# A change to a kernel

A Trainium2 kernel in raw Bass. Each change is traced through the code before it is run; then its result is given, and at the end why.

## The inputs

From the reference program:

~~~python
D_MODEL = 1024
BATCH = 1
SEQ = 1024
DEPTH = 2
N_META = 16
HEAD_DIM = 64
N_HEADS = D_MODEL // HEAD_DIM
N_A_LAYERS = DEPTH // 2
N_B_LAYERS = DEPTH - N_A_LAYERS
DECAY_LORA = 64
ICLR_LORA = 64
VRES_LORA = 32
Q_BLOCK = 128
NORM_EPS = 1e-6
GN_EPS = 64e-5
A_IN_WIDTH = 4 * D_MODEL + DECAY_LORA + ICLR_LORA
kernel_name = "yoco_rwkv7_fox_hybrid"
_drawn_inputs = setup_inputs
def setup_inputs(seed: int = 0) -> dict:
    key = jax.random.key(seed)
    ks = iter(jax.random.split(key, 40))
    D, H, NA, NB = D_MODEL, N_HEADS, N_A_LAYERS, N_B_LAYERS
    def nrm(shape, scale):
        return scale * jax.random.normal(next(ks), shape, jnp.float32)
    def unif(shape):
        return jax.random.uniform(next(ks), shape, jnp.float32, 0.05, 0.95)
    return {
        "x": nrm((BATCH, SEQ, D), 1.0),
        "meta_tokens": nrm((N_META, D), 1.0),
        "a_norm": 1.0 + nrm((NA, D), 0.1),
        "a_w_in": nrm((NA, D, A_IN_WIDTH), D ** -0.5),
        "a_shift_mu": unif((NA, A_IN_WIDTH)),
        "a_vres_down": nrm((NA - 1, D, VRES_LORA), D ** -0.5),
        "a_vres_mu": unif((NA - 1, VRES_LORA)),
        "a_vres_up": nrm((NA - 1, VRES_LORA, D), VRES_LORA ** -0.5),
        "a_vres_bias": 0.5 + nrm((NA - 1, D), 0.1),
        "a_decay_up": nrm((NA, DECAY_LORA, D), 0.5 * DECAY_LORA ** -0.5),
        "a_decay_bias": -0.5 + nrm((NA, D), 0.5),
        "a_iclr_up": nrm((NA, ICLR_LORA, D), ICLR_LORA ** -0.5),
        "a_iclr_bias": nrm((NA, D), 0.1),
        "a_k_k": 0.85 + nrm((NA, D), 0.05),
        "a_k_a": 1.0 + nrm((NA, D), 0.05),
        "a_r_k": nrm((NA, D), 0.1),
        "a_gn_w": 1.0 + nrm((NA, D), 0.1),
        "a_gn_b": nrm((NA, D), 0.02),
        "a_w_out": nrm((NA, D, D), 0.5 * D ** -0.5),
        "kv_norm": 1.0 + nrm((D,), 0.1),
        "kv_w": nrm((D, 2 * D + H), D ** -0.5),
        "kv_f_bias": 3.0 + nrm((H,), 0.5),
        "k_norm": 1.0 + nrm((HEAD_DIM,), 0.1),
        "b_norm": 1.0 + nrm((NB, D), 0.1),
        "b_w_in": nrm((NB, D, 2 * D), D ** -0.5),
        "b_q_norm": 1.0 + nrm((NB, HEAD_DIM), 0.1),
        "b_w_out": nrm((NB, D, D), 0.5 * D ** -0.5),
    }
def setup_inputs(seed=0):
    import zlib
    import numpy as np
    out = dict(_drawn_inputs(seed))
    spreads = {}
    factors = {'meta_tokens': 3.75,
     'a_decay_up': 3.6,
     'a_iclr_bias': 5.31,
     'a_k_k': 8.0,
     'a_k_a': 4.152,
     'a_gn_b': 8.0,
     'kv_norm': 4.775,
     'kv_f_bias': 2.835,
     'k_norm': 8.0,
     'b_norm': 4.862,
     'b_q_norm': 7.581}
    for name, (base, spread) in spreads.items():
        noise = np.random.default_rng([zlib.crc32(name.encode()), seed]).standard_normal(out[name].shape)
        drawn = base * np.exp(spread * noise) if base else spread * noise
        out[name] = __import__('jax').numpy.asarray(drawn.astype(out[name].dtype))
    for name, factor in factors.items():
        out[name] = (out[name] * factor).astype(out[name].dtype)
    return out
~~~

## The kernel

This version passes the check below. Parts that the changes do not touch are left out, as marked.

~~~python
from contextlib import ExitStack
import numpy as np
import concourse.bass as bass
from concourse import mybir
F32 = mybir.dt.float32
F32R = mybir.dt.float32r
BF16 = mybir.dt.bfloat16
ALU = mybir.AluOpType
ACT = mybir.ActivationFunctionType
AX = mybir.AxisListType
P = 128
D = 1024
SEQ = 1024
META = 16
T = SEQ + META
HD = 64
H = D // HD
KO = D // P
SEG = 348
TP = 3 * SEG
CH = 64
NT = 9
# ... lines 23 to 32 left out
SCALE = HD ** -0.5
(Q_MUR, Q_MUK, Q_MUV, Q_MUZ, Q_DB, Q_IB, Q_KK, Q_KA, Q_RK, Q_GW, Q_GB,
 Q_NR, Q_NK, Q_NV, Q_NZ, Q_HDB, Q_HIB, Q_NKA) = range(18)
NQ = 18
ROW_LORA, ROW_AN, ROW_KVN, ROW_BN, ROW_KN, ROW_QN, NROWS = 88, 89, 97, 105, 113, 114, 115
C_LORA = NQ * KO
C_AN, C_KVN, C_BN, C_KN, C_QN, C_NLORA = (C_LORA + 1, C_LORA + 9, C_LORA + 17, C_LORA + 25,
                                          C_LORA + 26, C_LORA + 27)
NCOLS = C_LORA + 28
class Signals:
# ... lines 43 to 48 stand in the diff
        self.up_loaded = sem("up_loaded")
        self.w_loaded0 = sem("w_loaded0")
        self.w_loaded1 = sem("w_loaded1")
# ... lines 52 to 55 left out
        self.proj_done = sem("proj_done")
# ... lines 57 to 63 stand in the diff
        self.x_evac = sem("x_evac")
        self.xt_stored = sem("xt_stored")
        self.h_sq = sem("h_sq")
        self.h_sumsq = sem("h_sumsq")
        self.h_ln = sem("h_ln")
        self.h_rstd = sem("h_rstd")
        self.xn_mul = sem("xn_mul")
        self.x_hi = sem("x_hi")
        self.x_lo = sem("x_lo")
# ... lines 73 to 131 left out
        self.s_done = sem("s_done")
# ... lines 133 to 139 stand in the diff
        self.gn_rstd = sem("gn_rstd")
# ... lines 141 to 198 left out
def build(nc, x, meta, rows, w_in, up, w_out, kv_w, f_bias, b_w_in, b_w_out, ident_d, masks_d, levels_d,
          causal_d, out):
    ctx = ExitStack()
    with ctx:
# ... lines 203 to 209 stand in the diff
        X_DONE, X_COPIED = (S.x_done0, S.x_done1), (S.x_copied0, S.x_copied1)
        H_LOADED, C_ROWS = (S.h_loaded0, S.h_loaded1), (S.c_rows0, S.c_rows1)
        xt_scr = nc.dram_tensor("xt_scr", (P, KO * TP), F32, kind="Internal").ap()
        oa_scr = nc.dram_tensor("oa_scr", (KO, P, TP), F32, kind="Internal").ap()
        ob_scr = nc.dram_tensor("ob_scr", (KO, P, SEQ), F32, kind="Internal").ap()
        c_scr = nc.dram_tensor("c_scr", (H, 2, TP), F32, kind="Internal").ap()
        ident = sb("ident", [P, P])
# ... lines 217 to 220 left out
        all_ones = sb("all_ones", [P, P])
# ... lines 222 to 225 left out
        params = sb("params", [P, NCOLS])
# ... lines 227 to 229 left out
        EPS_RMS, EPS_GN, LN_BACK = (cst[:, i:i + 1] for i in range(3))
        xh = sb("xh", [P, KO, TP], F32R)
        xl = sb("xl", [P, KO, TP], F32R)
        wr = sb("wr", [P, 2, KO, P])
        wh = sb("wh", [P, 4, KO, P], F32R)
        wl = sb("wl", [P, 4, KO, P], F32R)
        gp = sb("gp", [P, 2])
        ARENA = 24288
        with nc.sbuf_tensor("arena", [P, ARENA], F32) as arena:
# ... lines 239 to 248 left out
        ps = ctx.enter_context(nc.psum_tensor("ps", [P, 8, 512], F32))
        at = [0]
        def carve(n):
            at[0] += n
            assert at[0] <= ARENA, at[0]
            return arena[:, at[0] - n:at[0]]
# ... lines 255 to 257 left out
            return arena_b[:, at[0] - n:at[0]]
# ... lines 259 to 265 stand in the diff
        SEG_T = [(0, META + 2 * P)] + [(META + i * P, META + (i + 2) * P) for i in (2, 4, 6)]
        NSEG, SW = len(SEG_T), META + 2 * P
        reset = [carve(SW), carve(2 * P)]
        ar = carve(2 * NT * P).rearrange("p (a t) -> p a t", a=2)
        b_t, k_t, v_t = carve(3 * P), carve(3 * P), carve(3 * P)
# ... lines 271 to 307 left out
        G = [ps[:, 0:3, 0:SEG], ps[:, 3:6, 0:SEG]]
# ... lines 309 to 311 left out
        def param(c, n=1):
            return params[:, c:c + n]
        def q(i):
            return pp[:, i:i + 1]
        def f32(a):
# ... lines 317 to 322 stand in the diff
        N_B = N_F + 1
# ... lines 324 to 333 left out
        KSEG = [(t, i, 512 * i, min(512 * i + 512, META + (t + 1) * P)) for t in range(KO)
# ... lines 335 to 481 left out
        def _(sp_):
            sync = sp_
            for dst, src in ((ident[:, :], ident_d), (masks[:, :], masks_d), (levels[:, :], levels_d),
                             (causal_f, causal_d), (fb_in[0:H, :], f_bias)):
# ... lines 486 to 495 stand in the diff
                    if not isinstance(wait, int):
                        sync.sem_inc(S.w_asked, 1)
                sync.dma_start(wr[:, slot, :, 0:src.shape[2]], src).then_inc(W_LOADED[slot], 16)
# ... lines 499 to 510 left out
            sync.wait_ge(S.b_tilde, NSEG * KO)
# ... lines 512 to 518 stand in the diff
                    load_w(n, wo[:, :, (k - 1) * P:k * P], n % 2, n)
            for m in range(KO):
                if m >= 2:
                    sync.wait_ge(XT_LOADED[m % 2], 16 * (m // 2))
                sync.dma_start(h_t[:, m, :], xt_scr[:, m * TP:(m + 1) * TP]).then_inc(XT_LOADED[m % 2], 16)
# ... lines 524 to 533 left out
            sync.wait_ge(S.stacked, 10 * KO)
# ... lines 535 to 541 stand in the diff
                if m >= 2:
                    sync.wait_ge(S.fin_sum, m - 1)
                sync.dma_start(hres[m % 2], xt_scr[:, m * TP + META:m * TP + T]).then_inc(H_LOADED[m % 2], 16)
# ... lines 545 to 557 left out
        def _(pool):
            pool.memset(f32(ones_r[:, :]), 1.0).then_inc(S.setup_pool, 1)
            pool.memset(head_ones[:, :], 0.0).then_inc(S.setup_pool, 1)
            pool.wait_ge(S.setup_pool, 2)
            for e in range(2):
# ... lines 563 to 571 stand in the diff
                                   param(gain, KO).unsqueeze(2).to_broadcast([P, KO, width]),
                                   ALU.mult).then_inc(S.w_scaled, 1)
            def round_pool(p, s_, steps):
                F, n3 = NSEG * p + s_ + 1, NSEG * p + s_ - 3
                s1 = (s_ + 1) % NSEG
                t0, t1 = SEG_T[s1]
                n = t1 - t0
                dst = slice(3 * P - n, 3 * P)
                for st_ in steps:
# ... lines 581 to 583 left out
                    if kind == "decay":
                        pool.wait_ge(S.cumlog, F + 1)
                        pool.tensor_tensor(lw[:, 0:n], cum[:, 0:n], lw[:, 0:n], ALU.subtract).then_inc(S.cum_before, 1)
                    elif kind == "kraw":
# ... lines 588 to 590 left out
                        pool.tensor_tensor(kr[:, 0:n], kr[:, 0:n], mix[:, 0:n], ALU.mult).then_inc(S.k_new, 1)
# ... lines 592 to 596 left out
                    elif kind == "anorm":
                        pool.wait_ge(S.kk_norm, F + 1)
                        pool.wait_ge(S.kk_sumsq, F + 1)
                        pool.tensor_tensor(sq[:, 0:n], kk[:, 0:n], aa[:, 0:n], ALU.mult).then_inc(S.kk_a, 1)
                        pool.wait_ge(S.kk_a, F + 1)
                        pool.tensor_tensor(b_t[:, dst], sq[:, 0:n], cum[:, 0:n], ALU.mult).then_inc(S.b_tilde, 1)
                    elif kind == "split":
                        j, half = st_[1:]
# ... lines 605 to 613 left out
                    elif kind == "gn3":
# ... lines 615 to 618 left out
                            pool.sem_inc(S.out_free, 1)
# ... lines 620 to 626 stand in the diff
            round_pool(0, 0, round_order(0, True, False, False, True, False, False))
# ... lines 628 to 644 left out
            pool.dma_start(xt_scr, h_t.rearrange("p k t -> p (k t)")).then_inc(S.h_stored, 16)
# ... lines 646 to 651 left out
            pool.dma_start(c_scr[:, 0, :], f32(chi[0:H, :])).then_inc(S.c_stored, 16)
# ... lines 653 to 659 stand in the diff
                    pool.memset(f32(a[EXTRA, :]), 1.0).then_inc(S.setup_bp, 1)
# ... lines 661 to 682 left out
            pool.wait_ge(W_LOADED[N_BO % 2], 16 * (N_BO // 2 + 1))
# ... lines 684 to 689 left out
        def _(act):
            def split_hi(slot, loaded, scaled, hi_free, width=P, slot_hi=None):
                if scaled is None:
                    act.wait_ge(W_LOADED[slot], loaded)
                else:
                    act.wait_ge(S.w_scaled, scaled)
# ... lines 696 to 717 stand in the diff
                if after is not None:
                    act.wait_ge(S.proj_done, after)
# ... lines 720 to 731 stand in the diff
            act.wait_ge(S.shifted, 1)
            act.activation(lo[0:LORA, :], lo[0:LORA, :], ACT.Tanh).then_inc(S.lora_tanh, 1)
            def split_row(r, k):
                act.wait_ge(O_LOADED[k % 2], 16 * (KO // 2 * (r // 2) + k // 2 + 1))
                src = osq[k % 2] if r == 1 else obq[k % 2]
                act.activation(xh[:, k, 0:src.shape[1]], src, ACT.Copy).then_inc(S.x_hi, 1)
            def round_act_a(p, s_, steps):
# ... lines 739 to 745 left out
                t0, t1 = SEG_T[s1]
# ... lines 747 to 758 left out
                for st_ in steps:
# ... lines 760 to 861 left out
                    elif kind == "mm":
# ... lines 863 to 868 left out
                        act.activation(y_t[:, m0:m0 + 2 * P].rearrange("p (j c t) -> p j c t", j=2, c=2), got[:, :, :, 2, :],
                                       ACT.Copy).then_inc(S.y0_ready, 1)
                    elif kind == "gn1":
# ... lines 872 to 875 left out
                        act.activation(gsq[:, 0:g1 - g0], y_t[:, g0:g1], ACT.Square).then_inc(S.gn_sq, 1)
            act.sem_inc(S.gn_ln, 1)
# ... lines 878 to 884 stand in the diff
# ... lines 885 to 890 left out
            for s_ in range(3):
# ... lines 892 to 898 stand in the diff
            round_act_a(KO, 2, round_order(2, False, False, False, False, False))
            split_row(1, KO - 1)
            for m in range(KO):
                n = N_AO + m + 2
                if m < KO - 2:
                    split_hi(n % 2, 16 * (n // 2 + 1), None, n - 1)
# ... lines 905 to 907 left out
                act.activation(sq2[m % 2] if m else rstd, h_t[:, m, :], ACT.Square).then_inc(S.h_sq, 1)
# ... lines 909 to 915 stand in the diff
                act.activation(wh[:, (N_B + j) % 2, :, :], wr[:, (N_B + j) % 2, :, :], ACT.Copy).then_inc(S.w_hi, 1)
            def round_act(p, steps, c_next):
                first = p < 0
                for st_ in steps:
                    kind = st_[0]
                    if kind == "wsplit":
                        if p == KO - 1:
                            act.wait_ge(W_LOADED[(N_BO + 1) % 2], 16 * ((N_BO + 1) // 2 + 1))
# ... lines 924 to 932 left out
                    elif kind == "proj":
                        j, i, half = st_[1:]
# ... lines 935 to 956 left out
                    elif kind == "sumsq":
# ... lines 958 to 963 left out
                        act.activation(brs[:, i * SEG:(i + 1) * SEG], ps[:, B_G[local % 2], 0:SEG], ACT.Ln,
                                       scale=1.0 / HD, bias=EPS_RMS).then_inc(S.b_evac, 1)
# ... lines 966 to 1034 left out
                    elif kind == "scores":
                        e, g = st_[1:]
                        for i, w in enumerate(GROUPS[g]):
                            n_k, q0, n_q, _, _ = unit(w)
# ... lines 1039 to 1042 left out
                            act.activation(pt[n_ % 4][0:n_k, 0:n_q], ps[0:n_k, B_ST[i], 0:n_q], ACT.Exp,
                                           scale=SCALE).then_inc(S.p_exp, 1)
                    elif kind == "weighted":
# ... lines 1046 to 1048 left out
                        if kt == 4 * qb_ + 4:
# ... lines 1050 to 1055 left out
                            act.activation(den[b, c], ps[o, B_PV[qb_], :], ACT.Copy).then_inc(S.pv_read, 1)
# ... lines 1057 to 1065 left out
            for m in range(KO):
# ... lines 1067 to 1072 left out
                act.activation(fo[m % 2].rearrange("p (b t) c -> p b (t c)", b=2), ps[:, 4 + 2 * (m % 2):6 + 2 * (m % 2), :],
                               ACT.Copy).then_inc(S.fin_evac, 1)
        @block.vector
        def _(dve):
            def split_lo(slot, n, width=P, raw=None):
# ... lines 1078 to 1099 stand in the diff
            dve.wait_ge(S.consts_loaded, 80)
            dve.tensor_copy(causal[:, :], causal_f).then_inc(S.setup_dve, 1)
# ... lines 1102 to 1117 stand in the diff
                .then_inc(S.param_derived, 1)
            dve.tensor_scalar(param(Q_HDB * KO, 2 * KO), param(Q_DB * KO, 2 * KO), 0.5, None, ALU.mult)\
                .then_inc(S.param_derived, 1)
            dve.tensor_scalar(param(Q_NKA * KO, KO), param(Q_KA * KO, KO), -1.0, 1.0, ALU.mult, ALU.add)\
                .then_inc(S.param_derived, 1)
            dve.tensor_scalar(param(C_NLORA), param(C_LORA), -1.0, 1.0, ALU.mult, ALU.add)\
# ... lines 1124 to 1131 stand in the diff
                dve.memset(a, 1.0).then_inc(S.setup_dve, 1)
            dve.wait_ge(S.setup_dve, 11)
            dve.memset(reset[0][:, 0:1], 0.0).then_inc(S.setup_dve, 1)
            dve.memset(reset[0][:, META::CH], 0.0).then_inc(S.setup_dve, 1)
            dve.memset(reset[1][:, ::CH], 0.0).then_inc(S.setup_dve, 1)
            dve.memset(ar[:, :, 0:OFF], 0.0).then_inc(S.setup_dve, 1)
            for a in (b_t, k_t, v_t):
                dve.memset(a[:, 0:OFF], 0.0).then_inc(S.setup_dve, 1)
            dve.memset(mut_lo[:, 0:1], 0.0).then_inc(S.setup_dve, 1)
# ... lines 1141 to 1150 stand in the diff
                k = slice(4 * half, 4 * half + 4)
                if half:
# ... lines 1153 to 1158 left out
            for j in range(2):
                for half in range(2):
                    split_lo_a(0, j, half)
            dve.wait_ge(S.mu_done, 1)
# ... lines 1163 to 1169 stand in the diff
            def round_dve_a(p, s_, steps):
# ... lines 1171 to 1176 left out
                t0, t1 = SEG_T[s1]
# ... lines 1178 to 1180 left out
                def shift(out_, j, keep):
                    dve.wait_ge(S.mu_done, 4 * F + j + 2)
                    c = slice(2, n + 2) if s1 else slice(0, n)
                    dve.scalar_tensor_tensor(out_, ps[:, B_GA[(0, 1, 0, 0)[j]], c], q(keep), mut[j][:, c],
                                             ALU.mult, ALU.add).then_inc(S.shifted, 1)
# ... lines 1186 to 1347 left out
            dve.wait_ge(S.b_tilde, NSEG * KO)
# ... lines 1349 to 1355 stand in the diff
            round_dve_a(KO, 2, round_order(2, False, False, False, False, False))
            split_row(1, KO - 1)
            for m in range(KO):
                dve.wait_ge(S.proj_done, AFTER_A + N_AO + m + 1)
                dve.wait_ge(XT_LOADED[m % 2], 16 * (m // 2 + 1))
                dve.scalar_tensor_tensor(seg3(h_t[:, m, :]), GO[(N_AO + m) % 2], 0.5, seg3(h_t[:, m, :]), ALU.mult,
                                         ALU.add)\
                    .then_inc(S.res_added, 1)
# ... lines 1364 to 1377 stand in the diff
            dve.memset(vflat[0][:, :, HD:], 1.0).then_inc(S.setup_b, 1)
# ... lines 1379 to 1383 left out
            def round_dve(p, steps):
                for st_ in steps:
# ... lines 1386 to 1393 left out
                    elif kind == "proj":
                        j, i, half = st_[1:]
# ... lines 1396 to 1487 left out
        def _(pe):
            def products(group, slot, width=P, segs=3, seg=SEG, channels=range(KO)):
                for c in range(segs):
                    acc = group[0:width, c, 0:seg]
                    t = slice(c * seg, (c + 1) * seg)
                    for k in channels:
                        pe.matmul(acc, wh[:, slot, k, 0:width], xh[:, k, t], start=(k == 0), stop=False)
                        pe.matmul(acc, wl[:, slot, k, 0:width], xh[:, k, t], start=False, stop=False)
                        mm = pe.matmul(acc, wh[:, slot, k, 0:width], xl[:, k, t], start=False, stop=(k == KO - 1))
                return mm
            def over(group, lhs, src):
# ... lines 1499 to 1535 stand in the diff
                early, late = (p, s_), unit_back(p, s_, 1)
# ... lines 1537 to 1542 left out
                t0, t1 = SEG_T[s1]
# ... lines 1544 to 1556 left out
                for st_ in steps:
# ... lines 1558 to 1595 left out
                    elif kind == "amat":
# ... lines 1597 to 1605 left out
                        for a, src in enumerate((b_t, k_t)):
                            for i, (j, u) in enumerate(these):
                                for c, hc in enumerate(HALVES):
                                    l0, c0 = local_cols(u).start + c * CH, u * P + c * CH
                                    o = slice((4 * i + 2 * a) * CH, (4 * i + 2 * a + 2) * CH)
                                    for e in range(2):
                                        mm = pe.matmul(ps[hc, B_M[e], o], src[head(e), l0:l0 + CH],
                                                       ar[head(e), :, c0:c0 + CH], start=True, stop=True,
                                                       skip_group_check=True)
# ... lines 1615 to 1696 left out
                    elif kind == "wu":
# ... lines 1698 to 1702 left out
                        for x, j, e in blocks(su)[::-1]:
                            for hc in HALVES:
# ... lines 1705 to 1708 left out
                                else:
                                    mm = pe.matmul(ps[hc, B_R[1], x * P:(x + 1) * P], xs[hc, 0, x, :],
                                                   rows_l[hc, j, R_A:R_Q + 1:R_Q, head(e)], start=True, stop=True,
                                                   skip_group_check=True)
                        mm.then_inc(S.wu_done, 1)
                    elif kind == "mm":
# ... lines 1715 to 1721 left out
                        if su == 0:
                            h1 = HALVES[1]
                            for e in range(2):
# ... lines 1725 to 1727 left out
                                for a, pairs in enumerate((y0, n_0)):
                                    o = slice(META_AT + a * CH, META_AT + (a + 1) * CH)
                                    for i, (lhs, rhs) in enumerate(pairs):
                                        pe.matmul(ps[head(e), B_P, o], lhs, rhs, start=(i == 0), stop=(i == 1),
                                                  skip_group_check=True)
# ... lines 1733 to 1768 left out
                    elif kind == "y":
# ... lines 1770 to 1773 left out
                        for i in range(4):
                            c0 = (2 * u_ + 1) * P + i * CH
                            for e in range(2):
                                mm = pe.matmul(ps[head(e), B_SY, Y_AT + i * CH:Y_AT + (i + 1) * CH],
                                               st[head(e), (4 * u_ + i) % 8, :], ar[head(e), 1, c0:c0 + CH], start=True,
                                               stop=True, skip_group_check=True)
                        mm.then_inc(S.y_done, 1)
                    elif kind == "ao":
                        m, k = st_[1:]
                        if k == 0 and m == 0:
# ... lines 1784 to 1790 stand in the diff
                        pe.wait_ge(S.gn_sq, n2 + 1)
# ... lines 1792 to 1808 left out
# ... lines 1809 to 1815 stand in the diff
# ... lines 1816 to 1819 left out
                products(GO[n % 2], n % 2).then_inc(S.proj_done, 1)
            pe.wait_ge(S.res_added, KO)
# ... lines 1822 to 1830 stand in the diff
                for i in range(3):
                    t = slice(i * SEG, (i + 1) * SEG)
                    pe.matmul(G[0][:, i, :], wh[:, N_B % 2, k, :], xh[:, k, t], start=(k == 0), stop=False)
                    pe.matmul(G[0][:, i, :], wl[:, N_B % 2, k, :], xh[:, k, t], start=False, stop=False)
# ... lines 1835 to 1837 left out
            def round_pe(p, steps):
                first = p < 0
                for st_ in steps:
# ... lines 1841 to 1849 left out
                    if kind == "proj":
# ... lines 1851 to 1854 left out
                        half = st_[3]
# ... lines 1856 to 1876 left out
                    elif kind == "smax":
# ... lines 1878 to 1880 left out
                        t, _, k0, k1 = KSEG[i]
# ... lines 1882 to 1925 left out
                    elif kind == "weighted":
                        e, g = st_[1:]
                        for w in GROUPS[g]:
                            qb_, kt = UNITS[w]
                            n_k, q0, n_q, _, _ = unit(w)
# ... lines 1931 to 1937 left out
                            pe.matmul(ps[:, B_PV[qb_], q0 - 512 * qb_:512], vflat[e][0:n_k, kt, :],
                                      pt[n_ % 4][0:n_k, 0:n_q], start=(kt == 0), stop=(kt == 4 * qb_ + 4),
                                      skip_group_check=True).then_inc(S.pv_done, 1)
# ... lines 1941 to 1946 left out
            def back(m):
# ... lines 1948 to 1950 left out
                for t in range(KO):
                    mm = pe.transpose(ps[:, 4 + 2 * (m % 2) + t // 4, (t % 4) * P:(t % 4 + 1) * P],
                                      fin[m % 2][:, t * P:(t + 1) * P], ident[:, :])
                mm.then_inc(S.fin_tr, 1)
            def bank_pair(m):
# ... lines 1956 to 1962 stand in the diff
                        mm.then_inc(S.proj_done, 1)
            back(0)
            for m in range(2, KO):
                pe.wait_ge(S.w_lo, N_BO + m + 2)
                pe.wait_ge(S.fin_sum, m - 1)
                products(bank_pair(m), (N_BO + m) % 2, P, 2, 512).then_inc(S.proj_done, 1)
                back(m - 1)
            back(KO - 1)
def kernel(**inputs):
# ... lines 1972 to 1990 left out
    ident = np.eye(P, dtype=np.float32)
# ... lines 1992 to 2010 left out
~~~

## The check

Each version is built for the chip and then run in the instruction-level simulator with its race detector on. The run must end, and the outputs must be finite and agree with the reference within bounds. A version can fail by a data race, a semaphore race, a deadlock, NaN or inf, wrong values, a read of memory that it has not written, or a refusal by the build. The simulator fills memory that was never written with NaN and refuses most reads of bytes that still belong to an earlier tile.

## Change 1, to the kernel above

~~~diff
--- before.py
+++ after.py
@@ -43,6 +43,8 @@
     def __init__(self, sem):
         self.x_loaded0 = sem("x_loaded0")
         self.x_loaded1 = sem("x_loaded1")
+        self.x_loaded2 = sem("x_loaded2")
+        self.x_loaded3 = sem("x_loaded3")
         self.rows_loaded = sem("rows_loaded")
         self.w_asked = sem("w_asked")
         self.consts_loaded = sem("consts_loaded")
@@ -57,7 +59,6 @@
         self.param_tr = sem("param_tr")
         self.param_copied = sem("param_copied")
         self.param_derived = sem("param_derived")
-        self.pads_zero = sem("pads_zero")
         self.setup_dve = sem("setup_dve")
         self.setup_pool = sem("setup_pool")
         self.x_tr = sem("x_tr")
@@ -133,7 +134,7 @@
         self.s_ready = sem("s_ready")
         self.y_done = sem("y_done")
         self.y_added = sem("y_added")
-        self.centred = sem("centred")
+        self.x_diag = sem("x_diag")
         self.gn_sq = sem("gn_sq")
         self.gn_var = sem("gn_var")
         self.gn_ln = sem("gn_ln")
@@ -203,7 +204,8 @@
         def sb(name, shape, dt=F32):
             return ctx.enter_context(nc.sbuf_tensor(name, shape, dt))
         S = Signals(lambda name: ctx.enter_context(nc.semaphore(name)))
-        X_LOADED, W_LOADED = (S.x_loaded0, S.x_loaded1), (S.w_loaded0, S.w_loaded1)
+        X_LOADED = (S.x_loaded0, S.x_loaded1, S.x_loaded2, S.x_loaded3)
+        W_LOADED = (S.w_loaded0, S.w_loaded1)
         O_LOADED, FIN_STORED = (S.o_loaded0, S.o_loaded1), (S.fin_stored0, S.fin_stored1)
         XT_LOADED = (S.xt_loaded0, S.xt_loaded1)
         P_DONE, P_MASKED = (S.p_done0, S.p_done1), (S.p_masked0, S.p_masked1)
@@ -259,7 +261,9 @@
         h_t = carve(KO * TP).rearrange("p (k t) -> p k t", k=KO)
         sq2 = [carve(TP), carve(TP)]
         rstd = carve(TP)
-        xrow = [carve(D), carve(D)]
+        xrow = [carve(D) for _ in range(NT)]
+        dump, row_stat = carve(D), carve(NT)
+        diag = [carve(P) for _ in range(NT)]
         prow = carve(P)
         causal_f = carve(2 * P)
         at[0] = 0
@@ -317,6 +321,12 @@
             return a.bitcast(F32)
         TILE_TOK = [META] + [P] * KO
         TILE_AT = [0] + [META + P * i for i in range(KO)]
+        STATS = ((0, 4), (4, NT))
+        PARTS_X = [(0, 4), (4, 7), (7, NT)]
+        PART_T = [(TILE_AT[a], TILE_AT[b - 1] + TILE_TOK[b - 1]) for a, b in PARTS_X]
+        N_XN = len(PARTS_X) * KO
+        N_XL = N_XN // 2
+        tmp_x = [sq2[i // 2][:, (i % 2) * TP // 2:(i % 2 + 1) * TP // 2] for i in range(4)]
         N_A = 1
         N_AO = N_A + 4 * KO
         N_F = N_AO + KO
@@ -486,10 +496,10 @@
                 sync.dma_start(dst, src).then_inc(S.consts_loaded, 16)
             sync.dma_start(prow[0:NROWS, :], rows).then_inc(S.rows_loaded, 16)
             sync.dma_start(xrow[0][0:META, :], meta).then_inc(X_LOADED[0], 16)
-            for t in range(1, NT):
-                if t >= 2:
-                    sync.wait_ge(S.x_tr, t - 1)
-                sync.dma_start(xrow[t % 2][:, :], x[(t - 1) * P:t * P, :]).then_inc(X_LOADED[t % 2], 16)
+            for t in range(2, NT, 2):
+                if t >= 4:
+                    sync.wait_ge(X_LOADED[t % 4], 16 * (t // 4))
+                sync.dma_start(xrow[t], x[(t - 1) * P:t * P, :]).then_inc(X_LOADED[t % 4], 16)
             def load_w(n, src, slot, wait):
                 if wait is not None:
                     sync.wait_ge(S.w_lo, wait)
@@ -512,7 +522,7 @@
             for k in range(KO):
                 sync.wait_ge(S.out_free, NSEG * (k + 2))
                 if k >= 2:
-                    sync.wait_ge(S.x_lo, KO + k - 1)
+                    sync.wait_ge(S.x_lo, N_XL + k - 1)
                 sync.dma_start(osq[k % 2][:, 0:T], oa_scr[k][:, 0:T]).then_inc(O_LOADED[k % 2], 16)
                 if k in (3, 4):
                     n = N_AO + k - 1
@@ -535,7 +545,7 @@
             for k in range(KO):
                 sync.wait_ge(S.ob_free, 2 * k + 3)
                 if k >= 2:
-                    sync.wait_ge(S.x_lo, 3 * KO + k - 1)
+                    sync.wait_ge(S.x_lo, N_XL + 2 * KO + k - 1)
                 sync.dma_start(obq[k % 2], ob_scr[k]).then_inc(O_LOADED[k % 2], 16)
             out_v = out.rearrange("(t p) c -> p t c", p=P)
             def load_h(m):
@@ -563,9 +573,16 @@
                 b = slice(e * HD, (e + 1) * HD)
                 pool.memset(head_ones[b, b], 1.0).then_inc(S.setup_pool, 1)
             pool.wait_ge(S.setup_pool, 4)
-            pool.wait_ge(S.x_evac, NT)
-            pool.wait_ge(S.pads_zero, 1)
+            for a in (xh, xl):
+                pool.memset(f32(a[:, :, T:TP]), 0.0).then_inc(S.setup_pool, 1)
+            pool.wait_ge(S.setup_pool, 6)
+            pool.wait_ge(S.x_evac, NT + 2)
             pool.dma_start(xt_scr, h_t.rearrange("p k t -> p (k t)")).then_inc(S.xt_stored, 16)
+            for i in range(1, N_XN, 2):
+                (t0, t1), k = PART_T[i // KO], i % KO
+                pool.wait_ge(S.x_hi, i + 1)
+                pool.tensor_tensor(xl[:, k, t0:t1], tmp_x[i % 4][:, 0:t1 - t0], f32(xh[:, k, t0:t1]), ALU.subtract)\
+                    .then_inc(S.setup_pool, 1)
             def scale_w(slot, gain, loaded, width=P):
                 pool.wait_ge(W_LOADED[slot], loaded)
                 pool.tensor_tensor(wr[:, slot, :, 0:width], wr[:, slot, :, 0:width],
@@ -620,7 +637,7 @@
                         pool.wait_ge(S.out_ready, n3 + 1 + NSEG)
                         pool.dma_start(oa_scr[pair][:, g0:g1], y_t[:, g0:g1]).then_inc(S.out_stored, 16)
             pool.wait_ge(S.xt_stored, 16)
-            pool.wait_ge(S.x_lo, KO)
+            pool.wait_ge(S.x_lo, N_XL)
             pool.wait_ge(S.shifted, 1)
             pool.sem_inc(S.out_free, NSEG)
             round_pool(0, -1, FRONT_ONLY)
@@ -653,7 +670,7 @@
             pool.wait_ge(S.c_stored, 16)
             pool.dma_start(c_scr[:, 1, :], f32(clo[0:H, :])).then_inc(S.c_stored, 16)
             pool.wait_ge(S.h_stored, 16)
-            pool.wait_ge(S.x_lo, 3 * KO)
+            pool.wait_ge(S.x_lo, N_XL + 2 * KO)
             pool.wait_ge(S.w_scaled, 4)
             for e in range(2):
                 for a in (kb2[e], qb2[e], qc2[e]):
@@ -696,22 +713,13 @@
                 if hi_free is not None:
                     act.wait_ge(S.proj_done, hi_free + AFTER_A)
                 act.activation(wh[:, slot if slot_hi is None else slot_hi, :, 0:width], wr[:, slot, :, 0:width], ACT.Copy).then_inc(S.w_hi, 1)
-            def normalise(r):
-                if r == 0:
-                    for k in range(KO):
-                        if k >= 2:
-                            act.wait_ge(S.h_sumsq, k - 1)
-                        act.wait_ge(S.x_evac, NT)
-                        act.wait_ge(S.pads_zero, 1)
-                        act.activation(sq2[k % 2], h_t[:, k, :], ACT.Square).then_inc(S.h_sq, 1)
-                    split_hi(0, 16, None, None, slot_hi=3)
-                act.wait_ge(S.h_sumsq, KO + r)
-                act.wait_ge(S.setup_dve, 3)
+            def normalise():
+                act.wait_ge(S.h_sumsq, len(PARTS_X) + 1)
                 act.activation(seg3(rstd), G[0], ACT.Ln, scale=1.0 / D, bias=EPS_RMS).then_inc(S.h_ln, 1)
-                act.wait_ge(S.h_ln, r + 1)
+                act.wait_ge(S.h_ln, 3)
                 act.activation(rstd, rstd, ACT.Exp, scale=-0.5).then_inc(S.h_rstd, 1)
                 for k in range(KO):
-                    act.wait_ge(S.xn_mul, KO * r + k + 1)
+                    act.wait_ge(S.xn_mul, N_XN + k + 1)
                     act.activation(xh[:, k, :], sq2[k % 2], ACT.Copy).then_inc(S.x_hi, 1)
             def split_a(q_, j, half, after):
                 act.wait_ge(W_LOADED[(N_A + j) % 2], 32 * q_ + 16 * ((N_A + j) // 2 + 1))
@@ -720,12 +728,40 @@
                 k = slice(4 * half, 4 * half + 4)
                 act.activation(wh[:, j, k, :], wr[:, (N_A + j) % 2, k, :], ACT.Copy)\
                     .then_inc(S.w_hi if half else S.w_half, 1)
-            normalise(0)
-            for j in range(2):
-                for half in range(2):
-                    split_a(0, j, half, None)
+            def load_x(t):
+                act.dma_start(xrow[t], x[(t - 1) * P:t * P, :]).then_inc(X_LOADED[t % 4], 16)
+            load_x(1)
+            load_x(3)
+            act.wait_ge(S.setup_dve, 3)
+            act.wait_ge(S.x_evac, 2)
+            act.preload_act_table_set("natural_log")
+            for g, (a, b) in enumerate(STATS):
+                for t in range(a, b):
+                    n = TILE_TOK[t]
+                    act.wait_ge(X_LOADED[t % 4], 16 * (t // 4 + 1))
+                    act.activation(dump[0:n, :], xrow[t][0:n, :], ACT.Square, accum_out=row_stat[0:n, t:t + 1])\
+                        .then_inc(S.h_sq, 1)
+                    if t in (1, 3):
+                        load_x(t + 4)
+                act.wait_ge(S.h_sq, b)
+                act.activation(row_stat[:, a:b], row_stat[:, a:b], ACT.Ln, scale=1.0 / D, bias=EPS_RMS)\
+                    .then_inc(S.h_ln, 1)
+                act.wait_ge(S.h_ln, g + 1)
+                act.activation(row_stat[:, a:b], row_stat[:, a:b], ACT.Exp, scale=-0.5).then_inc(S.h_rstd, 1)
+                if g == 0:
+                    act.preload_act_table_set("natural_log")
+            split_hi(0, 16, None, None, slot_hi=3)
+            for c, (t0, t1) in enumerate(PART_T):
+                for k in range(KO):
+                    i = c * KO + k
+                    act.wait_ge(S.xn_mul, i + 1)
+                    act.activation(xh[:, k, t0:t1], tmp_x[i % 4][:, 0:t1 - t0], ACT.Copy).then_inc(S.x_hi, 1)
+                if c < 2:
+                    for half in range(2):
+                        split_a(0, c, half, None)
             act.wait_ge(S.xt_stored, 16)
-            act.wait_ge(S.x_lo, KO)
+            act.wait_ge(S.x_lo, N_XL)
+            act.wait_ge(S.setup_pool, 6 + N_XL)
             act.dma_start(upall, up).then_inc(S.up_loaded, 16)
             act.wait_ge(S.proj_done, 1)
             act.activation(seg3(mut_lo[:, 1:]), G[0], ACT.Copy, scale=param(C_LORA)).then_inc(S.mu_done, 1)
@@ -878,7 +914,7 @@
             for j in range(2, 4):
                 for half in range(2):
                     split_a(0, j, half, None)
-            act.wait_ge(S.setup_dve, 24)
+            act.wait_ge(S.setup_dve, 25)
             round_act_a(0, -1, FRONT_ONLY)
             round_act_a(0, 0, round_order(0, True, False, False, True, False, False))
             round_act_a(0, 1, round_order(1, True, True, False, True, False, False))
@@ -892,7 +928,7 @@
                 round_act_a(KO - 1, s_, round_order(s_, True, True, True, True, False))
             for n in (N_AO, N_AO + 1):
                 split_hi(n % 2, 16 * (n // 2 + 1), None, N_AO)
-            act.wait_ge(S.setup_dve, 26)
+            act.wait_ge(S.setup_dve, 27)
             round_act_a(KO - 1, NSEG - 1, last_round_order())
             round_act_a(KO, 0, round_order(0, False, True, True, False, False))
             round_act_a(KO, 1, tail_order())
@@ -909,7 +945,7 @@
             n = N_F
             split_hi(n % 2, None, 1, n - 1, H)
             split_hi((N_B + 0) % 2, None, 2, N_B - 2)
-            normalise(1)
+            normalise()
             def split_b(p, j):
                 act.wait_ge(S.w_scaled, 4 * p + 6 + j)
                 act.wait_ge(S.b_done, NCH * p + (15, 20, 25, 31)[j])
@@ -1078,22 +1114,37 @@
                 dve.wait_ge(S.w_hi, n + 1)
                 dve.tensor_tensor(wl[:, slot, :, 0:width], wr[:, slot if raw is None else raw, :, 0:width],
                                   f32(wh[:, slot, :, 0:width]), ALU.subtract).then_inc(S.w_lo, 1)
-            def normalise(r):
-                dve.wait_ge(S.h_rstd, r + 1)
+            def normalise():
+                dve.wait_ge(S.h_rstd, 3)
                 def lo(k):
-                    dve.wait_ge(S.x_hi, 2 * KO * r + k + 1)
+                    dve.wait_ge(S.x_hi, N_XN + KO + k + 1)
                     dve.tensor_tensor(xl[:, k, :], sq2[k % 2], f32(xh[:, k, :]), ALU.subtract).then_inc(S.x_lo, 1)
                 for k in range(KO):
                     if k >= 2:
                         lo(k - 2)
-                        dve.wait_ge(S.x_lo, 2 * KO * r + k - 1)
-                    if r == 0:
-                        dve.scalar_tensor_tensor(sq2[k % 2], h_t[:, k, :], param(C_AN + k), rstd, ALU.mult, ALU.mult)\
-                            .then_inc(S.xn_mul, 1)
-                    else:
-                        dve.tensor_tensor(sq2[k % 2], h_t[:, k, :], rstd, ALU.mult).then_inc(S.xn_mul, 1)
+                        dve.wait_ge(S.x_lo, N_XL + KO + k - 1)
+                    dve.tensor_tensor(sq2[k % 2], h_t[:, k, :], rstd, ALU.mult).then_inc(S.xn_mul, 1)
                 lo(KO - 2)
                 lo(KO - 1)
+            def row_diag(t):
+                n = TILE_TOK[t]
+                dve.tensor_scalar(diag[t][0:n, 0:n], ident[0:n, 0:n], row_stat[0:n, t:t + 1], None, ALU.mult)\
+                    .then_inc(S.x_diag, 1)
+            def x_normed(i):
+                c, k = i // KO, i % KO
+                t0, t1 = PART_T[c]
+                dve.wait_ge(S.h_sumsq, c + 1)
+                if i >= 4 and i % 2:
+                    dve.wait_ge(S.setup_pool, 6 + (i - 4) // 2 + 1)
+                elif i >= 4:
+                    dve.wait_ge(S.x_lo, (i - 4) // 2 + 1)
+                dve.scalar_tensor_tensor(tmp_x[i % 4][:, 0:t1 - t0], h_t[:, k, t0:t1], param(C_AN + k),
+                                         ps[:, 4 + c, 0:t1 - t0], ALU.mult, ALU.mult).then_inc(S.xn_mul, 1)
+            def x_low(i):
+                (t0, t1), k = PART_T[i // KO], i % KO
+                dve.wait_ge(S.x_hi, i + 1)
+                dve.tensor_tensor(xl[:, k, t0:t1], tmp_x[i % 4][:, 0:t1 - t0], f32(xh[:, k, t0:t1]), ALU.subtract)\
+                    .then_inc(S.x_lo, 1)
             for i, val in enumerate((RMS_EPS, GN_EPS, 0.5 * float(np.log(LN_SCALE)), 0.0)):
                 dve.memset(cst[:, i:i + 1], val).then_inc(S.setup_dve, 1)
             dve.memset(all_ones[:, :], 1.0).then_inc(S.setup_dve, 1)
@@ -1102,16 +1153,11 @@
             dve.tensor_copy(identb[:, :], ident[:, :]).then_inc(S.setup_dve, 1)
             for a in (identc, identf):
                 dve.tensor_tensor(a[:, :], ident[:, 0:CH], ident[:, CH:], ALU.add).then_inc(S.setup_dve, 1)
-            dve.memset(h_t[:, :, T:TP], 0.0).then_inc(S.pads_zero, 1)
-            for t in range(NT):
-                dve.wait_ge(S.x_tr, t + 1)
-                g, n = 2 * (t % 2), TILE_TOK[t]
-                dve.tensor_copy(h_t[:, :, TILE_AT[t]:TILE_AT[t] + n],
-                                ps[:, g:g + 2, :].rearrange("p b (k t) -> p (b k) t", k=4)[:, :, 0:n])\
-                    .then_inc(S.x_evac, 1)
+            dve.memset(h_t[:, :, T:TP], 0.0).then_inc(S.x_evac, 1)
+            dve.memset(row_stat, 1.0).then_inc(S.x_evac, 1)
             dve.wait_ge(S.param_tr, 1)
-            dve.tensor_copy(params[:, 0:ROW_LORA], ps[:, 6, 0:ROW_LORA]).then_inc(S.param_copied, 1)
-            dve.tensor_copy(params[:, C_LORA:C_LORA + NROWS - ROW_LORA], ps[:, 6, ROW_LORA:NROWS])\
+            dve.tensor_copy(params[:, 0:ROW_LORA], ps[:, 7, 0:ROW_LORA]).then_inc(S.param_copied, 1)
+            dve.tensor_copy(params[:, C_LORA:C_LORA + NROWS - ROW_LORA], ps[:, 7, ROW_LORA:NROWS])\
                 .then_inc(S.param_copied, 1)
             dve.wait_ge(S.param_copied, 2)
             dve.tensor_scalar(param(Q_NR * KO, 4 * KO), param(Q_MUR * KO, 4 * KO), -1.0, 1.0, ALU.mult, ALU.add)\
@@ -1124,8 +1170,32 @@
                 .then_inc(S.param_derived, 1)
             dve.memset(f32(wl[:, 1, 0, 0:1]), 0.0).then_inc(S.w_lo, 1)
             dve.wait_ge(S.w_lo, 1)
+            for t in range(NT):
+                dve.wait_ge(S.x_tr, t + 1)
+                g, n = 2 * (t % 2), TILE_TOK[t]
+                dve.tensor_copy(h_t[:, :, TILE_AT[t]:TILE_AT[t] + n],
+                                ps[:, g:g + 2, :].rearrange("p b (k t) -> p (b k) t", k=4)[:, :, 0:n])\
+                    .then_inc(S.x_evac, 1)
+                if t == 3:
+                    dve.wait_ge(S.h_rstd, 1)
+                    for u in range(4):
+                        row_diag(u)
+                if t == 6:
+                    for i in range(4):
+                        x_normed(i)
+            dve.wait_ge(S.h_rstd, 2)
+            for t in range(4, NT):
+                row_diag(t)
             split_lo(3, 0, raw=0)
-            normalise(0)
+            for i in range(4, N_XN):
+                if i % 2 == 0:
+                    x_low(i - 4)
+                x_normed(i)
+            x_low(N_XN - 4)
+            x_low(N_XN - 2)
+            dve.wait_ge(S.xt_stored, 16)
+            dve.wait_ge(S.x_lo, N_XL)
+            dve.wait_ge(S.setup_pool, 6 + N_XL)
             dve.wait_ge(S.xt_stored, 16)
             dve.wait_ge(S.x_lo, KO)
             for a in reset:
@@ -1141,10 +1211,9 @@
             dve.memset(pc[:, 0:1], 1.0).then_inc(S.setup_dve, 1)
             for a in mut:
                 dve.memset(a[:, 0:1], 0.0).then_inc(S.setup_dve, 1)
-            dve.wait_ge(S.setup_pool, 4)
             dve.scalar_tensor_tensor(centre, head_ones[:, :], -1.0 / HD, ident[:, :], ALU.mult, ALU.add)\
-                .then_inc(S.centred, 1)
-            dve.wait_ge(S.setup_dve, 24)
+                .then_inc(S.setup_dve, 1)
+            dve.wait_ge(S.setup_dve, 25)
             dve.sem_inc(S.gn_scaled, 1)
             dve.sem_inc(S.out_ready, NSEG)
             def split_lo_a(q_, j, half):
@@ -1163,7 +1232,7 @@
             dve.scalar_tensor_tensor(seg3(lo), G[0], param(C_NLORA), seg3(mut_lo[:, 0:TP]), ALU.mult, ALU.add)\
                 .then_inc(S.shifted, 1)
             def split_row(r, k):
-                dve.wait_ge(S.x_hi, KO * r + k + 1)
+                dve.wait_ge(S.x_hi, N_XN + KO * (r - 1) + k + 1)
                 src = osq[k % 2] if r == 1 else obq[k % 2]
                 dve.tensor_tensor(xl[:, k, 0:src.shape[1]], src, f32(xh[:, k, 0:src.shape[1]]), ALU.subtract)\
                     .then_inc(S.x_lo, 1)
@@ -1349,7 +1418,7 @@
             dve.wait_ge(S.z_gate, NSEG * KO)
             for a in osq:
                 dve.memset(a[:, T:TP], 0.0).then_inc(S.setup_dve, 1)
-            dve.wait_ge(S.setup_dve, 26)
+            dve.wait_ge(S.setup_dve, 27)
             round_dve_a(KO - 1, NSEG - 1, last_round_order())
             round_dve_a(KO, 0, round_order(0, False, True, True, False, False))
             round_dve_a(KO, 1, tail_order())
@@ -1364,14 +1433,14 @@
                 if m + 2 < KO:
                     split_lo((N_AO + m) % 2, N_AO + m + 2)
                 if m:
-                    dve.wait_ge(S.h_sq, KO + m + 1)
+                    dve.wait_ge(S.h_sq, NT + m + 1)
                     if m > 1:
                         dve.wait_ge(S.h_acc, m - 1)
                     dve.tensor_tensor(rstd, rstd, sq2[m % 2], ALU.add).then_inc(S.h_acc, 1)
             split_lo(N_F % 2, N_F, H)
             split_lo(N_B % 2, N_B)
-            normalise(1)
-            dve.wait_ge(S.x_lo, 3 * KO)
+            normalise()
+            dve.wait_ge(S.x_lo, N_XL + 2 * KO)
             dve.wait_ge(S.proj_done, AFTER_A + N_F + 1)
             g = G[N_F % 2]
             dve.tensor_scalar(seg3(f_in[0:H, :]), g[0:H], fb_in[0:H, :], None, ALU.add).then_inc(S.f_logit, 1)
@@ -1499,37 +1568,45 @@
                 for c in range(3):
                     mm = pe.matmul(group[:, c, :], lhs, src[:, c * SEG:(c + 1) * SEG], start=True, stop=True)
                 return mm
-            def sum_squares(r):
-                for k in range(KO):
-                    pe.wait_ge(S.h_sq, KO * r + k + 1)
-                    for c in range(3):
-                        mm = pe.matmul(G[0][:, c, :], all_ones[:, :], sq2[k % 2][:, c * SEG:(c + 1) * SEG],
-                                       start=(k == 0), stop=(k == KO - 1))
-                    mm.then_inc(S.h_sumsq, 1)
             pe.wait_ge(S.consts_loaded, 80)
+            pe.wait_ge(S.rows_loaded, 16)
+            pe.transpose(ps[:, 7, 0:NROWS], prow[0:NROWS, :], ident[0:NROWS, 0:NROWS]).then_inc(S.param_tr, 1)
+            def spread(c):
+                a, b = PARTS_X[c]
+                pe.wait_ge(S.x_diag, 4 if c == 0 else NT)
+                for t in range(a, b):
+                    n, t0 = TILE_TOK[t], TILE_AT[t] - TILE_AT[a]
+                    mm = pe.matmul(ps[:, 4 + c, t0:t0 + n], all_ones[0:n, :], diag[t][0:n, 0:n], start=True, stop=True,
+                                   skip_group_check=True)
+                mm.then_inc(S.h_sumsq, 1)
+            pe.wait_ge(S.setup_dve, 9)
             for t in range(NT):
-                pe.wait_ge(X_LOADED[t % 2], 16 * (t // 2 + 1))
+                pe.wait_ge(X_LOADED[t % 4], 16 * (t // 4 + 1))
                 if t >= 2:
-                    pe.wait_ge(S.x_evac, t - 1)
+                    pe.wait_ge(S.x_evac, t + 1)
                 n = TILE_TOK[t]
                 for k in range(KO):
                     mm = pe.transpose(ps[:, 2 * (t % 2) + k // 4, (k % 4) * P:(k % 4) * P + n],
-                                      xrow[t % 2][0:n, k * P:(k + 1) * P], ident[0:n, 0:n])
+                                      xrow[t][0:n, k * P:(k + 1) * P], ident[0:n, 0:n])
                 mm.then_inc(S.x_tr, 1)
-            pe.wait_ge(S.rows_loaded, 16)
-            pe.transpose(ps[:, 6, 0:NROWS], prow[0:NROWS, :], ident[0:NROWS, 0:NROWS]).then_inc(S.param_tr, 1)
-            pe.wait_ge(S.x_evac, NT)
-            pe.wait_ge(S.setup_dve, 9)
-            sum_squares(0)
+                if t == 5:
+                    spread(0)
+            spread(1)
+            spread(2)
             pe.wait_ge(S.w_lo, 2)
-            pe.wait_ge(S.h_rstd, 1)
-            for k in range(KO):
-                pe.wait_ge(S.x_lo, k + 1)
-                mm = products(G[0], 3, channels=[k])
+            pe.wait_ge(S.x_evac, NT + 2)
+            pe.wait_ge(S.setup_pool, 6)
+            for c in range(3):
+                pe.wait_ge(S.x_lo, KO // 2 * (c + 1))
+                pe.wait_ge(S.setup_pool, 6 + KO // 2 * (c + 1))
+                t = slice(c * SEG, (c + 1) * SEG)
+                for k in range(KO):
+                    pe.matmul(G[0][:, c, :], wh[:, 3, k, :], xh[:, k, t], start=(k == 0), stop=False)
+                    pe.matmul(G[0][:, c, :], wl[:, 3, k, :], xh[:, k, t], start=False, stop=False)
+                    mm = pe.matmul(G[0][:, c, :], wh[:, 3, k, :], xl[:, k, t], start=False, stop=(k == KO - 1))
             mm.then_inc(S.proj_done, 1)
             pe.wait_ge(S.lora_tanh, 1)
-            pe.wait_ge(S.setup_pool, 4)
-            pe.wait_ge(S.centred, 1)
+            pe.wait_ge(S.setup_dve, 25)
             def round_pe_a(p, s_, steps):
                 F, n0 = NSEG * p + s_ + 1, NSEG * p + s_
                 n1, n2 = n0 - 1, n0 - 2
@@ -1784,7 +1861,7 @@
                             pe.wait_ge(S.w_lo, N_AO + 3)
                             pe.wait_ge(S.rp_ready, NSEG * KO)
                             pe.wait_ge(S.y0_ready, NSEG * KO)
-                        pe.wait_ge(S.x_lo, KO + k + 1)
+                        pe.wait_ge(S.x_lo, N_XL + k + 1)
                         products(GO[(N_AO + m) % 2], (N_AO + m) % 2, channels=[k])
                     elif kind == "gn2":
                         g0, g1 = SEG_T[(s_ - 2) % NSEG]
@@ -1809,7 +1886,7 @@
             round_pe_a(KO, 1, tail_order())
             round_pe_a(KO, 2, round_order(2, False, False, False, False, False))
             pe.wait_ge(S.gn_rstd, NSEG * KO)
-            pe.wait_ge(S.x_lo, 2 * KO)
+            pe.wait_ge(S.x_lo, N_XL + KO)
             for n in (N_AO, N_AO + 1):
                 products(GO[n % 2], n % 2, channels=[KO - 1]).then_inc(S.proj_done, 1)
             for m in range(2, KO):
@@ -1822,9 +1899,9 @@
             pe.wait_ge(S.h_acc, KO - 1)
             over(G[0], all_ones[:, :], rstd).then_inc(S.h_sumsq, 1)
             pe.wait_ge(S.w_lo, N_B + 2)
-            pe.wait_ge(S.h_ln, 2)
+            pe.wait_ge(S.h_ln, 3)
             for k in range(KO):
-                pe.wait_ge(S.x_lo, 2 * KO + k + 1)
+                pe.wait_ge(S.x_lo, N_XL + KO + k + 1)
                 mm = products(G[N_F % 2], N_F % 2, H, channels=[k])
                 if k == KO - 1:
                     mm.then_inc(S.proj_done, 1)
@@ -1956,7 +2033,7 @@
                 return ps[:, 2 * (m % 2):2 * (m % 2) + 2, :]
             pe.wait_ge(S.w_lo, N_BO + 3)
             for k in range(KO):
-                pe.wait_ge(S.x_lo, 3 * KO + k + 1)
+                pe.wait_ge(S.x_lo, N_XL + 2 * KO + k + 1)
                 for m in range(2):
                     mm = products(bank_pair(m), (N_BO + m) % 2, P, 2, 512, channels=[k])
                     if k == KO - 1:
~~~

### Trace

1. Hunks in order.
- Signals: `x_loaded2`, `x_loaded3` and `x_diag` added, `pads_zero` and `centred` removed.
- `X_LOADED` becomes four semaphores.
- Arena: nine `xrow`, plus `dump`, `row_stat` and nine `diag`. Constants `PARTS_X`, `N_XN`, `N_XL`, `tmp_x` are new.
- Sync: loads even tiles only; `x_lo` waits rebased.
- Pool: zeroes pads of `xh`/`xl`, does odd low parts counted on `setup_pool`; waits rebased.
- ACT: loads odd tiles, computes row statistics, splits in parts; `normalise` is second-use only; `setup_dve` 24→25, 26→27.
- DVE: parameter copies moved ahead, bank 6→7; `row_diag`, `x_normed`, `x_low` new; `centre` counted on `setup_dve`.
- PE: parameter transpose first, `spread` into banks 4 to 6, first projection by column segment; waits rebased.

2. Space. From the first carve shown: 8352 + 2088 + 1044 + 9216 + 1024 + 9 + 1152 + 128 + 256 = 23269 words, against `ARENA = 24288`. That leaves 1019 words (4076 bytes), and `carve` asserts it. The arena itself does not grow.

3. Net semaphores are +1. The total of names is in lines left out, so the limit cannot be checked.

4. Loads. `X_LOADED[0]` takes t=0, 4, 8: sync waits 16 before t=4 and 32 before t=8. Slot 2 takes t=2, 6, with a wait of 16 before t=6. ACT issues 5 only after its own wait for `X_LOADED[1]` at 16, and 7 after `X_LOADED[3]` at 16. Could two DMAs in flight share one count? No: each successor is issued after the full 16, which is what the Trainium skill on DMA semaphores requires. Consumers wait `16 * (t // 4 + 1)`: 16 for t=3, 32 for t=4, 48 for t=8.

5. Row statistics. DVE's pad memset and `dve.memset(row_stat, 1.0)` bring `x_evac` to 2, and ACT waits for 2. Partitions 16 to 127 of column 0 therefore hold 1.0, so Ln has initialised input. Ln on columns 0:4 waits `h_sq` 4, and on 4:9 waits 9. Exp waits `h_ln` 1 and 2. `EPS_RMS` is covered by `setup_dve` 3.

6. Is `dump` safe? Each Square writes `dump[0:n, :]`, with no wait on the previous Square's `h_sq` between t=1, 2, 3, or between 4 and 8. Nobody reads `dump`. This is write after write on one engine, and the Trainium skill says ScalarE is strict FIFO; its measured same-engine hazard is read after write. Yet the kernel puts `dve.wait_ge(S.setup_dve, 11)` between the full and partial memsets of `reset`, and a similar wait around `head_ones`. Whether the detector wants that for equal-order writes is not shown. It stays a residual risk; the values are unaffected.

7. PE transposes. Tile t needs tile t-2 evacuated: with two initial counts that is 2+(t-1)=t+1, matching `pe.wait_ge(S.x_evac, t + 1)`. For t=2 it is 3 and for t=8 it is 9. Bank pairs 0-1 and 2-3 alternate safely.

8. Does the new interleaving lock? PE at t=5 needs `x_evac` 6, which is tile 3 evacuated. DVE then waits `h_rstd` 1, which depends only on ACT, loads and DVE's own earlier memsets. Four diagonals give `x_diag` 4 and `spread(0)` proceeds. DVE evacuates 4, 5 and 6, then `x_normed(0..3)` needs `h_sumsq` 1, already due. PE finishes 7 and 8 (t=8 needs tile 6, evacuated before `x_normed`). Then `h_rstd` 2, `x_diag` 9 and `spread(1)`, `spread(2)` follow. No cycle.

9. Spread maths. `all_ones[0:n, :]` transposed times a diagonal gives rstd of each token on all 128 partitions. Widths are 400, 384 and 256, each within 512. Repeated `start=True` clears bits in that bank, not data, and no product is accumulated further. `x_normed` has one PSUM tensor input, which is legal for VectorE.

10. Does DVE read `h_t` too soon after its own evacuation? Part 0 needs tiles 0 to 3: PE saw `x_evac` 6 before issuing `h_sumsq` 1. Part 1 needs tiles 4 to 6: PE saw 9. Part 2 needs 7 and 8, which PE has not waited for directly. However, `x_normed(5)` waits `setup_pool` 7, whose Pool instruction follows `pool.wait_ge(S.x_evac, NT + 2)`. So all nine copies are acquired before i=16.

11. `tmp_x` reuse. i=4 waits `x_lo` 1, the low part of i=0. i=5 waits `setup_pool` 7, the low part of i=1; i=7 waits 8. i=22 waits `x_lo` 10, i=18's; i=23 waits `setup_pool` 6+9+1=16, i=19's. Each low part had waited `x_hi`, so the ACT read has ended too. DVE runs `x_low(0)` through `x_low(18)`, then 20 and 22: twelve. Pool runs twelve, reaching 18. Slots are 522 words, against width 400.

12. PE first projection. Segment 0 (0:348) lies in part 0, waits 4 and 10. Segment 1 (348:696) ends before 784, waits 8 and 14. Segment 2 waits 12 and 18; pads come from Pool at `setup_pool` 6. `x_evac` 11 frees banks 0 to 2. Later writes into banks 4 to 6 follow the last wait, which implies `x_normed(23)` ended.

13. Weight splitting. ACT's j=1 split needs `W_LOADED[0]` at 32. The load into slot 0 needs the n=0 low split by the slot rule; that call lies in left-out lines, while visible loads use wait n. `split_lo(3, 0, raw=0)` gives `w_lo` 2 before `x_normed(4)`, so wait 2 is met without needing later `x_hi`.

14. Overlays. Before the phase-A memsets DVE waits `xt_stored`, `x_lo` 12 and `setup_pool` 18; ACT does likewise before `upall`. Those chains include the last reads of `xrow`, `diag` and `tmp_x`. The leftover `x_lo, KO` wait is weaker and harmless.

15. Later counts. `x_hi`: 24, then 8 per pass, so r=1 starts at 24, normalise at 32, r=3 at 40; waits agree. `x_lo`: 12, 20, 28; agree. `xn_mul` starts at 24, `h_sq` at 9, `h_sumsq` reaches 4, `h_ln` and `h_rstd` reach 3; agree. `setup_dve`: one extra for `centre` gives 25 and 27. `head_ones` is covered by `setup_pool` 18, and PE waits 25 before using `centre`.

16. Weighing. The riskiest new read is part 2 of `h_t`, closed by `pool.wait_ge(S.x_evac, NT + 2)` through `setup_pool` 7. What remains open is repeated writing of `dump` (possible race report), the unseen semaphore total, and the unseen `preload_act_table_set`. No certain failure follows from the printed lines, so a pass is the forecast.

Verdict before the run: it passes the check (chance of passing: 69 in 100).

### Result

The version failed with a data race.

~~~text
RaceCondition: Single-core race (core 0)
WRITE(arena) without proper synchronization with prior op WRITE(arena) which is Activation instruction #3, but this WRITE is only synchronized with Activation instructions through #0.
Prior Instruction I-1199 : ACT Activation wait:S[x_loaded0]>=16 out=[dt.float32@arena_set+20700:[[24288, 16], [1, 1024]], dt.float32@arena_set+21724:[[24288, 16], [1, 1]]] in=[dt.float32@arena_set+11484:[[24288, 16], [1, 1024]], 0, 1, 0] func=ActivationFunctionType.Square  update:S[h_sq]++1
Current Instruction I-1201 : ACT Activation wait:S[x_loaded1]>=16 out=[dt.float32@arena_set+20700:[[24288, 128], [1, 1024]], dt.float32@arena_set+21725:[[24288, 128], [1, 1]]] in=[dt.float32@arena_set+12508:[[24288, 128], [1, 1024]], 0, 1, 0] func=ActivationFunctionType.Square  update:S[h_sq]++1
~~~

## Trying a fix

Step 6 already found this fault. I-1199 and I-1201 are the Squares of t=0 and t=1, both writing `dump` at arena offset 20700, with no `h_sq` wait between them. Each Square needs the previous one's count; t=2, 3 and 5 to 8 share the slip.

~~~diff
--- before.py
+++ after.py
@@ -740,4 +740,6 @@
                     n = TILE_TOK[t]
                     act.wait_ge(X_LOADED[t % 4], 16 * (t // 4 + 1))
+                    if t:
+                        act.wait_ge(S.h_sq, t)
                     act.activation(dump[0:n, :], xrow[t][0:n, :], ACT.Square, accum_out=row_stat[0:n, t:t + 1])\
                         .then_inc(S.h_sq, 1)
~~~

Before tile t's Square, exactly t Squares have raised `h_sq`, so waiting for t orders every write of `dump` after the one before it. The wait names only earlier work of the same engine, so it cannot lock, and no count or carved space changes. What remains is a second fault hidden behind this early one, in the reordered loads, the `tmp_x` reuse or left-out lines; the printed waits there appear complete, so a pass is likely. Chance of passing: 82 in 100.

The patched version passed the check.

The run confirms the cause: with each Square waiting for the count of the one before it, the patched version, not run on a chip, passes. The patch cures the fault by a real order. At t=4 the wait adds nothing, because `act.wait_ge(S.h_sq, b)` with b=4 already stands before it. Given up is any overlap of consecutive Squares inside one group; no part of the change is undone.

## Why change 1 failed

The rule comes from the message: a ScalarE write over an SBUF tile must be ordered after the completion of the earlier ScalarE write there, even where nothing reads the bytes. Before the change, `normalise` held `act.wait_ge(S.h_sumsq, k - 1)` before it reused `sq2[k % 2]`; PE raised that count only after its own wait for the earlier Square's `h_sq`.

Nothing reads `dump`, so its final bytes cannot matter to a result, and the Trainium skill calls the ScalarE queue strict FIFO. Harm on a chip is unlikely: the objection is the checker's.

The trace in hindsight. Step 6 stood on the fault and named it, then left it as "a residual risk", and step 16 forecast a pass. Its list, "between t=1, 2, 3, or between 4 and 8", leaves out the pair t=0 and t=1, which is the pair that the message reports. It leaned on strict FIFO, which is issue order; completion order was assumed.

Step 6 also quoted the evidence against itself: `dve.wait_ge(S.setup_dve, 11)` stands between full and partial memsets of `reset`, and a wait on `setup_pool` stands before the partial memset of `head_ones`. Both guard write after write on one engine, with no reader between.

The sum in step 2, 23269 words, is right: its first four terms, 8352 + 2088 + 1044 + 9216, give the offset of `dump` in the message.

To carry over. When a loop in raw Bass writes one fixed SBUF tile on every trip, even as a throwaway output, check that each trip is ordered after the completion of the last write of that tile, even on one engine and with no reader.
